# A change to a kernel

A Trainium2 kernel in raw Bass. Each change is traced through the code before it is run; then its result is given, and at the end why.

## The inputs

From the reference program:

~~~python
D_MODEL = 1024
BATCH = 1
SEQ = 256
DEPTH = 2
CHUNK = 64
Q_BLOCK = 128
MEM_LEN = 256
A_HEADS = 8
A_HEAD_DIM = 64
A_LEFT_CHUNKS = 8
A_BAND = (A_LEFT_CHUNKS + 1) * CHUNK
A_REL_MIN = -(CHUNK - 1)
A_REL_MAX = 256
A_REL_SIZE = A_REL_MAX - A_REL_MIN + 1
B_HEADS = 8
B_Q_LORA = 384
B_KV_LORA = 256
B_NOPE = 64
B_ROPE = 32
B_V = 64
ROPE_BASE = 10000.0
C_HEADS = 8
C_HEAD_DIM = 64
N_BRANCHES = 3
BRANCH_WIDTH = 512
A_COLS = 3 * A_HEADS * A_HEAD_DIM
B_COLS = B_Q_LORA + B_KV_LORA + B_ROPE
C_COLS = 3 * C_HEADS * C_HEAD_DIM
GATE_COLS = N_BRANCHES * D_MODEL
IN_COLS = A_COLS + B_COLS + C_COLS + C_HEADS + GATE_COLS
XA_HEADS = 4
XA_HEAD_DIM = 128
FFN_HIDDEN = ((8 * D_MODEL // 3 + 255) // 256) * 256
LN_EPS = 1e-5
RMS_EPS = 1e-6
CTX_LEN = 256
GRID_W = 64
A_WIDTH = 512
A_GROUPS = 4
CHUNK_2 = 128
B_QK_DIM = 64
B_V_DIM = 2 * B_QK_DIM
B_WIDTH = B_HEADS * B_V_DIM
QK_COLS = 2 * B_HEADS * B_QK_DIM
ROPE_THETA = 10000.0
C_WIDTH = 512
CONV_W = 3
N_BRANCH = 3
A_U = 0
def setup_inputs(seed=0):
    out = dict(first_inputs(seed))
    for name, value in second_inputs(seed + 1).items():
        if name != "x":
            out[name + "_2"] = value
    return out
def setup_inputs(seed=0):
    import zlib
    import numpy as np
    out = dict(_drawn_inputs(seed))
    spreads = {}
    factors = {'b_gate': 8.0,
     'b_q_norm': 8.0,
     'b_kv_norm': 8.0,
     'norm1_g_2': 4.497,
     'norm2_g_2': 18.791,
     'sgu_ln_g_2': 49.944,
     'sgu_b_2': 49.648,
     'q_norm_g_2': 29.551,
     'k_norm_g_2': 34.774,
     'lam_q1_2': 3.299,
     'lam_k1_2': 200.0,
     'lam_q2_2': 6.346,
     'lam_k2_2': 200.0,
     'subln_g_2': 200.0,
     'ffn_conv_b_2': 20.447}
    for name, (base, spread) in spreads.items():
        noise = np.random.default_rng([zlib.crc32(name.encode()), seed]).standard_normal(out[name].shape)
        drawn = base * np.exp(spread * noise) if base else spread * noise
        out[name] = __import__('jax').numpy.asarray(drawn.astype(out[name].dtype))
    for name, factor in factors.items():
        out[name] = (out[name] * factor).astype(out[name].dtype)
    return out
~~~

## The kernel

This version passes the check below. Parts that the changes do not touch are left out, as marked.

~~~python
from collections import Counter
from contextlib import ExitStack, contextmanager
import concourse.bass as bass
from concourse import mybir
F32, F32R, I32, BF16 = mybir.dt.float32, mybir.dt.float32r, mybir.dt.int32, mybir.dt.bfloat16
ALU, ACT, AX = mybir.AluOpType, mybir.ActivationFunctionType, mybir.AxisListType
P, D, T, L = 128, 1024, 256, 2
KD = D // P
CH = 512
SLOTS, UNIT = 4, 1024
FFN = 2816
NCH = FFN // 256
# ... lines 13 to 17 left out
QL, KVL, NH = 384, 256, 8
# ... lines 19 to 21 left out
P2 = dict(norm1=0, norm2=8, sgu_g=16, q_g=20, k_g=21, sub_g=22, conv=23, ffn_conv=35, ada_b=211)
NP2 = 259
# ... lines 24 to 38 left out
    def next(self, sem, n=1, view=""):
        self.seen[(sem.name, view)] += n
        return self.value((sem.name, view))
    def ahead(self, sem, n=1, view=""):
        value = self.next(sem, n, view)
        self.seen[(sem.name, view)] -= n
        return value
    def skip(self, sem, n=1, view=""):
        self.seen[(sem.name, view)] += n
    @contextmanager
    def loop(self, count):
        me = (self.name, self.n)
        self.n += 1
        before = Counter(self.seen)
        with self.eng.Fori(0, count) as i:
            self.loops.append((i, self.strides.get(me, {})))
            yield i
            self.loops.pop()
        per = {k: v - before[k] for k, v in self.seen.items() if v != before[k]}
        self.found[me] = per
        for k, v in per.items():
            self.seen[k] = before[k] + v * count
def at(start, n):
    return slice(start, start + n) if isinstance(start, int) else bass.ds(start, n)
def build(nc, a, strides):
    found = {}
    with ExitStack() as ctx:
        def sb(name, words, dt=F32, parts=P):
            return ctx.enter_context(nc.sbuf_tensor(name, [parts, words], dt))
        x = sb("x", KD * T)
        in_hi, in_lo = sb("in_hi", KD * T, F32R), sb("in_lo", KD * T, F32R)
        Z = sb("Z", 72 * T)
        br_hi, br_lo = sb("br_hi", 16 * T, F32R), sb("br_lo", 16 * T, F32R)
        raw = [sb(f"raw{i}", UNIT) for i in range(SLOTS)]
# ... lines 73 to 75 left out
        probs = sb("probs", 4 * CH)
        ytok = sb("ytok", 2 * T)
        c1, c2 = sb("c1", NC1), sb("c2", NC2 + 4)
        cosE, sinE = sb("cosE", T), sb("sinE", T)
        par1_all, par1 = sb("par1_all", L * NP1), sb("par1", NP1)
        par2_all, par2 = sb("par2_all", L * NP2), sb("par2", NP2)
        mods_all, mod = sb("mods_all", L * 48 * 2), sb("mod", 48)
        mscale = sb("mscale", 16)
        silc = sb("silc", 16)
        small = sb("small", 256)
# ... lines 86 to 90 left out
        lin = ctx.enter_context(nc.psum_tensor("lin", [P, 2, 2 * CH], F32))
        aux = ctx.enter_context(nc.psum_tensor("aux", [P, 4, CH], F32))
        def sem(name):
            return ctx.enter_context(nc.semaphore(name))
        raw_free = sem("raw_free")
        hi_ready = sem("hi_ready")
        lo_ready = sem("lo_ready")
        units_used = sem("units_used")
        x_ready = sem("x_ready")
        x_hi = sem("x_hi")
        inputs_ready = sem("inputs_ready")
# ... lines 102 to 109 left out
        proj_ready = sem("proj_ready")
# ... lines 111 to 158 left out
        yb_norm = sem("yb_norm")
        yb_trans = sem("yb_trans")
        yb_hi = sem("yb_hi")
# ... lines 162 to 167 stand in the diff
        c_landed = sem("c_landed")
        pos_landed = sem("pos_landed")
        zconst_landed = sem("zconst_landed")
        rope_ang = sem("rope_ang")
        rope_sin = sem("rope_sin")
        setup_done = sem("setup_done")
        landed = [ctx.enter_context(nc.semaphore(f"landed{i}")) for i in range(SLOTS)]
        lin_free = [ctx.enter_context(nc.semaphore(f"lin_free{i}")) for i in range(2)]
        def zt(i, n=1):
            return Z[:, i * T:(i + n) * T]
# ... lines 178 to 188 left out
        def chunk_units(unit, view, k, kn, kper, c, width=CH):
            for j in range(0, kn, kper):
                unit(view[:, at(k + j, kper), at(c, width)])
# ... lines 192 to 194 left out
        def ffn_units(unit, loop, gu, down, l):
# ... lines 196 to 204 left out
                down_pair(2 * i)
                gate_up(2 * i + 2)
                down_pair(2 * i + 1)
# ... lines 208 to 214 stand in the diff
            chunk_units(unit, w_in1, k, KD, 2, B_COL)
            chunk_units(unit, w_in1, k, KD, 4, B_COL + CH, 160)
            for j in range(3):
                chunk_units(unit, w_in1, k, KD, 2, C_COL + j * CH)
            chunk_units(unit, w_in1, k, KD, 4, F_COL, NH)
            for j in range(4):
# ... lines 221 to 226 stand in the diff
                    chunk_units(unit, w_in1, k, KD, 2, d * CH + (GATE_COL + n * D))
                    chunk_units(unit, wbr, l * 12 + n * 4, 4, 1, d * CH)
            wide_units(unit, kview(a["w_mix_out"]), k, KD)
            for j in range(2):
                chunk_units(unit, kview(a["xa_w_kv"]), k, KD, 2, j * CH)
            chunk_units(unit, kview(a["xa_w_q"]), k, KD, 2, 0)
            wide_units(unit, kview(a["xa_w_o"]), l * 4, 4)
            ffn_units(unit, loop, gu1, kview(a["ffn_w_down"]), l)
        def second_units(unit, loop, l):
# ... lines 236 to 242 left out
            with loop(2) as d:
                for n, (k0, kn, kper) in enumerate(br):
                    chunk_units(unit, w_in2, k, KD, 2, d * CH + (GATE2_COL + n * D))
                    chunk_units(unit, mix, l * 24 + k0, kn, kper, d * CH)
            wide_units(unit, mix, l * 24, KD)
            ffn_units(unit, loop, gu2, kview(a["ffn_down_2"]), l)
# ... lines 249 to 270 stand in the diff
            def load(src):
                slot = n[0] % SLOTS
                n[0] += 1
                dst = raw[slot][:, 0:src.free_size()].rearrange("p (k c) -> p k c", k=src.shape[1])
                sp.dma_start(dst, src).then_inc(landed[slot], 16)
            ada = kview(a["ada_w_2"])
            def load_ada(src):
# ... lines 278 to 303 stand in the diff
                n[0] += 1
# ... lines 305 to 311 stand in the diff
            n = [0]
            ident, ones = c1[:, 0:128], c1[:, 128:256]
            def tile(buf, i, n=1):
                return buf[:, i * T:(i + n) * T]
# ... lines 316 to 321 stand in the diff
                pe.matmul(out, wh, xh, start=start, stop=False, skip_group_check=True)
                pe.matmul(out, wh, xl, start=False, stop=False, skip_group_check=True)
                return pe.matmul(out, wl, xh, start=False, stop=stop, skip_group_check=True)
            def feature_chunk(p, kn, kper, base=0, src=None, width=CH, tiles=((0, P), (P, P), (2 * P, P), (3 * P, P))):
                xh, xl = src or (in_hi, in_lo)
                pe.wait_ge(lin_free[p], t.next(lin_free[p]))
                for k0 in range(0, kn, kper):
# ... lines 329 to 334 left out
                    mm.then_inc(units_used, 1)
# ... lines 336 to 339 left out
            def token_chunk(p, src=None):
                xh, xl = src or (in_hi, in_lo)
                pe.wait_ge(lin_free[p], t.next(lin_free[p]))
# ... lines 343 to 366 left out
            def ffn():
# ... lines 368 to 370 left out
                def down(hp):
                    pe.wait_ge(hid_lo, t.next(hid_lo))
                    for k in range(2):
# ... lines 374 to 378 left out
                        mm.then_inc(units_used, 1)
# ... lines 380 to 386 left out
                for k in range(2):
                    for half in range(2):
# ... lines 389 to 393 left out
                        mm.then_inc(units_used, 1)
            def merge(bases, kns, ready, n):
                with t.loop(2):
                    for br in range(3):
                        feature_chunk(0, KD, 2)
# ... lines 399 to 405 stand in the diff
                        pe.wait_ge(bias_landed, t.ahead(bias_landed, 32))
                        pe.wait_ge(rope_done, t.ahead(rope_done))
                        pe.wait_ge(ftok_read, t.ahead(ftok_read))
                    pe.wait_ge(staged, t.next(staged))
                    for s in range(2):
                        for tt in range(2):
                            out = aux[:, s, tt * T:(tt + 1) * T]
                            mm = pe.matmul(out, q_st[0:rows, s * T + tt * P:s * T + (tt + 1) * P],
                                           k_st[0:rows, s * 2 * T:s * 2 * T + T], start=True, stop=not rel)
                            if rel:
                                mm = pe.matmul(out, c1[:, C1["flip"]:C1["flip"] + P],
# ... lines 417 to 422 stand in the diff
                        pe.wait_ge(exp_done, t.next(exp_done))
                        for tt in range(2):
                            for kt in range(2):
# ... lines 426 to 431 stand in the diff
                    values(pair, 1, vbase, dv)
                    pe.wait_ge(y_tok_ready, t.next(y_tok_ready))
                    w = 2 * dv // P
# ... lines 435 to 448 left out
            def first_layer():
                pe.wait_ge(inputs_ready, t.next(inputs_ready))
# ... lines 451 to 502 left out
                pe.wait_ge(lin_free[0], t.next(lin_free[0]))
                pe.wait_ge(lin_free[1], t.next(lin_free[1]))
# ... lines 505 to 523 left out
                head_pairs(4, 64, 8, 64, True)
                t.skip(bias_landed, 32)
                t.skip(rope_done)
# ... lines 527 to 532 stand in the diff
                pe.wait_ge(inputs_ready, t.next(inputs_ready))
                feature_chunk(1, KD, 2, 0, (br_hi, br_lo))
                feature_mean(aux[:, 3, 0:T], x, resid_ready, mean_ready)
                token_chunk(0, (br_hi, br_lo))
# ... lines 537 to 543 stand in the diff
                feature_mean(aux[:, 3, T:2 * T], zt(32, 8), sq_ready, var_ready)
                pe.wait_ge(inputs_ready, t.next(inputs_ready))
                ffn()
                feature_mean(lin[:, 0, 0:T], x, resid_ready, mean_ready)
                feature_mean(lin[:, 0, T:2 * T], zt(32, 8), sq_ready, var_ready)
            def qk_norm_tiles(rotate):
                with t.loop(4):
                    pe.wait_ge(qk_sq, t.next(qk_sq))
                    pe.matmul(aux[:, 2, :], c2[:, C2["blk"]:C2["blk"] + P], probs[:, 0:CH],
                              start=True, stop=True).then_inc(qk_ss, 1)
                    if rotate:
                        pe.wait_ge(qk_norm, t.next(qk_norm))
                        pe.matmul(aux[:, 3, :], c2[:, C2["perm"]:C2["perm"] + P], probs[:, CH:2 * CH],
                                  start=True, stop=True).then_inc(qk_swap, 1)
# ... lines 558 to 578 left out
            def second_layer(kts, rotate):
# ... lines 580 to 591 left out
                pe.wait_ge(lin_free[1], t.next(lin_free[1]))
# ... lines 593 to 602 left out
                pe.wait_ge(lin_free[0], t.next(lin_free[0]))
                pe.wait_ge(lin_free[1], t.next(lin_free[1]))
# ... lines 605 to 611 left out
                pe.wait_ge(inputs_ready, t.next(inputs_ready))
                wide(KD, (in_hi, in_lo))
                feature_mean(aux[:, 3, 0:T], zt(0, 8), sq_ready, var_ready)
                pe.wait_ge(inputs_ready, t.next(inputs_ready))
# ... lines 616 to 637 stand in the diff
            feature_chunk(0, KD, 2)
            feature_chunk(1, KD, 2)
# ... lines 640 to 649 stand in the diff
        def _(act):
            t = Count(act, "act", strides, found)
            n = [0]
            def hi_parts(count):
                for _ in range(count):
                    slot = n[0] % SLOTS
                    n[0] += 1
                    act.wait_ge(landed[slot], t.next(landed[slot], 16))
                    act.wait_ge(units_used, t.next(units_used))
                    act.activation(whi[slot][:, :], raw[slot][:, :], ACT.Copy).then_inc(hi_ready, 1)
            def chunk_done(units):
                hi_parts(units)
                act.wait_ge(units_used, t.next(units_used, units, "done"))
# ... lines 663 to 665 left out
            def evacuate(p, units, dst, src=None, func=ACT.Copy):
                chunk_done(units)
                act.activation(dst, lin[:, p, :] if src is None else src, func).then_inc(lin_free[p], 1)
            def input_hi(dst, src):
                act.wait_ge(x_ready, t.next(x_ready))
                act.activation(dst, src, ACT.Copy).then_inc(x_hi, 1)
            def root(dst, src, done, scale, e):
                act.activation(dst, src, ACT.Sqrt, bias=eps[0:dst.shape[0], e:e + 1], scale=scale).then_inc(done, 1)
# ... lines 674 to 680 left out
            def head_pairs(pairs, masked):
                with t.loop(pairs):
                    for s in range(2):
                        act.wait_ge(maxed, t.next(maxed))
                        for tt in range(2):
                            c, o = 2 * s + tt, slice(s * CH + tt * T, s * CH + (tt + 1) * T)
                            act.activation(probs[:, o], probs[:, o] if masked else aux[:, s, tt * T:(tt + 1) * T], ACT.Exp,
                                           bias=small[:, 132 + c:133 + c], accum_out=small[:, 136 + c:137 + c])
                        act.drain().then_inc(exp_done, 1)
                    for s in range(2):
                        act.wait_ge(trans_done, t.next(trans_done))
                        act.activation(probs[:, (2 + s) * CH:(3 + s) * CH], aux[:, 2, :], ACT.Copy).then_inc(pt_ready, 1)
            def gates(bias):
                with t.loop(2):
                    if bias:
                        act.wait_ge(gate_bias, t.next(gate_bias))
                    for br in range(3):
                        chunk_done(4)
                        if bias:
                            for j in range(4):
                                i = act.activation(zt(4 * br + j), lin[:, 0, j * T:(j + 1) * T], ACT.Sigmoid,
                                                   bias=gbias[:, 4 * br + j:4 * br + j + 1])
# ... lines 703 to 724 left out
            def first_layer(l):
                for tt in range(2):
                    src = a["rel"][at(l * NH, NH), :]
                    win = bass.AP(src.tensor, src.offset + (129 - tt * P), [[1, P], [2 * T, NH], [1, T]])
                    act.dma_start(zt(50 + tt * NH, NH).rearrange("p (h t) -> p h t", h=NH), win).then_inc(bias_landed, 16)
# ... lines 730 to 746 left out
                act.activation(small[:, 64:80], small[:, 48:64], ACT.Exp, scale=-1.0)
                act.drain()
                act.activation(small[:, 80:96], small[:, 64:80], ACT.Ln, bias=eps[:, 2:3]).then_inc(f_log, 1)
                for half in range(2):
# ... lines 751 to 757 stand in the diff
                                   ACT.Copy).then_inc(lin_free[0], 1)
# ... lines 759 to 764 stand in the diff
                act.wait_ge(mem_landed, t.next(mem_landed, 16))
                act.activation(br_hi[:, 0:8 * T], zt(20, 8), ACT.Copy).then_inc(x_hi, 1)
# ... lines 767 to 772 left out
                act.drain().then_inc(proj_ready, 1)
# ... lines 774 to 788 left out
            def qk_norm_tiles(first):
                with t.loop(4) as i:
                    act.activation(probs[:, 0:CH], zdyn(i * 2 + first, 2), ACT.Square).then_inc(qk_sq, 1)
                    act.wait_ge(qk_ss, t.next(qk_ss))
                    root(q_st[:, :], aux[:, 2, :], qk_std, 1.0 / 64, 1)
                    act.wait_ge(qk_done, t.next(qk_done))
# ... lines 795 to 797 left out
            def diff_heads(kts):
                with t.loop(4):
                    for s in range(2):
                        for tt in range(2):
                            act.wait_ge(maxed, t.next(maxed))
                            for m in range(2):
                                act.activation(probs[:, m * CH:m * CH + kts * P], aux[:, m, 0:kts * P], ACT.Exp,
                                               bias=small[:, 132 + m:133 + m], accum_out=small[:, 136 + m:137 + m])
# ... lines 806 to 809 left out
            def second_layer(l, kts, rotate):
# ... lines 811 to 825 left out
                act.drain().then_inc(proj_ready, 1)
# ... lines 827 to 836 left out
                act.activation(small[:, 176:192], small[:, 160:176], ACT.Sqrt, scale=2.0 ** -16).then_inc(yb_std, 1)
                act.wait_ge(yb_trans, t.next(yb_trans))
                act.activation(br_hi[:, 4 * T:12 * T], lin[:, :, :].rearrange("p a b -> p (a b)"), ACT.Copy,
                               scale=small[:, 20:21]).then_inc(yb_hi, 1)
# ... lines 841 to 847 left out
                act.wait_ge(resid2, t.next(resid2))
            for p in range(2):
# ... lines 850 to 861 stand in the diff
            evacuate(1, 4, zt(20, 4))
            evacuate(0, 4, zt(24, 4))
            evacuate(1, 4, zt(28, 4))
# ... lines 865 to 879 stand in the diff
        def _(dve):
            t = Count(dve, "dve", strides, found)
            settle = dve.drain
            def copy(dst, src):
                return dve.tensor_scalar(dst, src, 1.0, None, ALU.mult)
            def tt_(dst, a0, b0, op):
                return dve.tensor_tensor(dst, a0, b0, op)
            def skip(units):
                t.skip(units_used, units)
            def chunk_done(units):
                dve.wait_ge(units_used, t.next(units_used, units))
            def input_lo(dst, src, hi):
                dve.wait_ge(x_hi, t.next(x_hi))
                tt_(dst, src, hi.bitcast(F32), ALU.subtract).then_inc(inputs_ready, 1)
            def split(dst, src):
                hi, lo = dst
                settle().then_inc(x_ready, 1)
                input_lo(lo, src, hi)
            def pair(hi, lo, i, k):
                return hi[:, i * T:(i + k) * T], lo[:, i * T:(i + k) * T]
            linear_in = pair(in_hi, in_lo, 0, KD)
            def residual(units, src):
                chunk_done(units)
                for p in range(2):
                    xs = x[:, p * 4 * T:(p + 1) * 4 * T]
                    if src is None:
                        dve.scalar_tensor_tensor(xs, xs, ALPHA, lin[:, p, :], ALU.mult, ALU.add).then_inc(lin_free[p], 1)
# ... lines 907 to 909 left out
            def layer_norm(g, b, mean):
                dve.wait_ge(mean_ready, t.next(mean_ready))
                tt_(three(x[:, :], KD), three(x[:, :], KD), over(mean, KD), ALU.subtract).then_inc(centred, 1)
# ... lines 913 to 917 left out
                for k in range(KD):
                    xs = x[:, k * T:(k + 1) * T]
                    dve.tensor_scalar(xs, xs, par1[:, g + k:g + k + 1], par1[:, b + k:b + k + 1], ALU.mult, ALU.add)
# ... lines 921 to 927 stand in the diff
                    last.then_inc(staged, 1)
                    for s in range(2):
                        dve.wait_ge(scores_done, t.next(scores_done))
                        scores, src = probs[:, s * CH:(s + 1) * CH], aux[:, s, :]
                        if mask:
                            mask(i, s, scores, src)
                            settle()
                            src = scores
                        dve.tensor_reduce(small[:, 128 + 2 * s:130 + 2 * s], three(src, 2), AX.X, ALU.max)
                        settle()
                        dve.tensor_scalar(small[:, 132 + 2 * s:134 + 2 * s], small[:, 128 + 2 * s:130 + 2 * s], -1.0, None,
                                          ALU.mult).then_inc(maxed, 1)
                    dve.wait_ge(exp_done, t.next(exp_done, 2))
                    dve.reciprocal(small[:, 140:144], small[:, 136:140])
                    settle()
                    dve.wait_ge(pv_done, t.next(pv_done, 2))
                    for s in range(2):
                        last = tt_(three(ytok[:, :], 2)[:, :, s * dv:(s + 1) * dv],
                                   three(aux[:, 3, s * 2 * dv:(s + 1) * 2 * dv], 2),
                                   small[:, 140 + 2 * s:142 + 2 * s].unsqueeze(2).to_broadcast([P, 2, dv]), ALU.mult)
                    last.then_inc(y_tok_ready, 1)
                    dve.wait_ge(y_trans_done, t.next(y_trans_done))
                    w = 2 * dv // P
                    hi, lo = (b[:, at(i * (w * T) + y * T, w * T)] for b in (br_hi, br_lo))
# ... lines 952 to 957 stand in the diff
                    return stage_half(kd, i + k, s, 1.0)
                return stage
            def stage_latent(i, s, qd, kd):
                dve.tensor_scalar(qd[0:96, :], zdyn(i * 2 + (18 + s), 1, 0, 96), 96 ** -0.5, None, ALU.mult)
                return copy(kd[0:96, :], zdyn(i * 2 + (26 + s), 1, 0, 96))
            def stage_memory(i, s, qd, kd):
                dve.wait_ge(proj_ready, t.ahead(proj_ready))
# ... lines 965 to 967 left out
            def mask_chunks(i, s, dst, src):
                tt_(dst, src, chunk_mask, ALU.add)
            def mask_forget(i, s, dst, src):
                bias = three(zt(50, 16), 2)[:, :, at(i * (2 * T) + s * T, T)]
                tt_(three(dst, 2), three(src, 2), bias, ALU.subtract)
            def merge(acc, tmp):
                with t.loop(2) as d:
                    if acc == 40:
                        copy(gbias[:, :], par1[:, at(d * 12 + P1["b_gate"], 12)]).then_inc(gate_bias, 1)
                    out = zdyn(d * 4 + acc, 4)
                    for br in range(3):
                        dve.wait_ge(gates_ready, t.next(gates_ready))
                        chunk_done(8)
                        tt_(out if br == 0 else zt(tmp, 4), lin[:, 1, :], zt(4 * br, 4), ALU.mult).then_inc(lin_free[1], 1)
# ... lines 982 to 986 left out
            def ffn(conv):
                def hidden(p, units, j):
                    if conv:
# ... lines 990 to 1003 left out
                        for c in range(4):
                            last = dve.scalar_tensor_tensor(o[c][:, 0:T - 1], u[c][:, 1:T], w[c][:, 2:3], o[c][:, 0:T - 1],
# ... lines 1006 to 1027 left out
            def first_layer(l):
# ... lines 1029 to 1045 left out
                tt_(av, v, nv, ALU.max).then_inc(f_abs, 1)
# ... lines 1047 to 1049 left out
                tt_(lf, small[:, 208:224], ln, ALU.subtract).then_inc(logf_ready, 1)
                dve.wait_ge(f_bc, t.next(f_bc))
                copy(small[:, 112:128], aux[:, 3, 0:16]).then_inc(ftok_read, 1)
                dve.wait_ge(rope_swap, t.next(rope_swap))
                dve.wait_ge(proj_ready, t.next(proj_ready))
# ... lines 1055 to 1058 left out
                tt_(kr, probs[64:96, 0:T], probs[64:96, T:2 * T], ALU.add).then_inc(rope_done, 1)
                settle()
                dve.tensor_scalar(three(Z[64:96, 26 * T:34 * T], NH), over(kr, NH, 32), 1.0, None, ALU.mult)
                with t.loop(4) as i:
                    q = zdyn(i * 2 + 18, 2, 0, 96)
                    tt_(three(probs[0:96, CH:2 * CH], 2), three(q, 2), over(cosE[0:96, :], 2, 96), ALU.mult)
                    dve.wait_ge(rope_swap, t.next(rope_swap))
                    tt_(three(probs[0:96, 0:CH], 2), three(aux[0:96, 2, :], 2), over(sinE[0:96, :], 2, 96), ALU.mult)
# ... lines 1067 to 1083 stand in the diff
                residual(8, None)
                layer_norm(P1["ln_mix_g"], P1["ln_mix_b"], aux[:, 3, 0:T])
                head_pairs(2, stage_memory, P, None, 0)
                t.skip(proj_ready)
# ... lines 1088 to 1092 left out
            def layer_params(l, stream):
                copy(par2[:, :], par2_all[:, at(l * NP2, NP2)])
                copy(mod[:, :], mods_all[:, :].rearrange("p (t s) -> p t s", s=2)[:, at(l * 48, 48), stream])
                settle()
                for i, (sc, g) in enumerate(((8, P2["norm1"]), (32, P2["norm2"]))):
                    dve.scalar_tensor_tensor(mscale[:, 8 * i:8 * i + 8], mod[:, sc:sc + 8], 1.0, par2[:, g:g + 8],
                                             ALU.add, ALU.mult)
                settle()
            def rms_modulate(i, shift):
                dve.wait_ge(std_ready, t.next(std_ready))
                dve.reciprocal(q_st[:, 0:T], q_st[:, 0:T])
                settle()
                tt_(three(zt(8, 8), KD), three(x[:, :], KD), over(q_st[:, 0:T], KD), ALU.mult)
                settle()
                for k in range(KD):
                    dve.tensor_scalar(zt(8 + k), zt(8 + k), mscale[:, 8 * i + k:8 * i + k + 1], mod[:, shift + k:shift + k + 1],
                                      ALU.mult, ALU.add)
                split(linear_in, zt(8, 8))
# ... lines 1111 to 1119 left out
            def qk_norm_tiles(first, gain, rotate):
                g = par2[:, gain:gain + 1]
                cos, sin = c2[:, C2["cos"]:C2["cos"] + T], c2[:, C2["sin"]:C2["sin"] + T]
                with t.loop(4) as i:
                    z = zdyn(i * 2 + first, 2)
                    dve.wait_ge(qk_std, t.next(qk_std))
                    dve.reciprocal(q_st[:, :], q_st[:, :])
                    settle()
                    if not rotate:
                        dve.scalar_tensor_tensor(z, z, g, q_st[:, :], ALU.mult, ALU.mult)
                    else:
                        qn, sw = probs[:, CH:2 * CH], probs[:, 2 * CH:3 * CH]
                        dve.scalar_tensor_tensor(qn, z, g, q_st[:, :], ALU.mult, ALU.mult).then_inc(qk_norm, 1)
                        settle()
                        dve.wait_ge(qk_swap, t.next(qk_swap))
                        tt_(three(sw, 2), three(aux[:, 3, :], 2), over(sin, 2), ALU.mult)
                        tt_(three(qn, 2), three(qn, 2), over(cos, 2), ALU.mult)
                        settle()
                        tt_(z, qn, sw, ALU.add)
                    settle().then_inc(qk_done, 1)
            def diff_heads(kts):
                ratio = small[:, 144:146]
                with t.loop(4) as i:
                    if kts == 4:
                        dve.wait_ge(kv_landed, t.ahead(kv_landed, 16))
                    for s in range(2):
                        for m in range(2):
                            stage_half(q_st[:, m * T:(m + 1) * T], i + (8 + 4 * m), s, 64 ** -0.5)
                            last = stage_half(k_st[:, m * CH:m * CH + T], i + (16 + 4 * m), s, 1.0)
                            if kts == 4:
                                last = stage_half(k_st[:, m * CH + T:(m + 1) * CH], i + (44 + 4 * m), s, 1.0)
# ... lines 1151 to 1169 left out
            def second_layer(l, stream, kts, rotate):
# ... lines 1171 to 1209 left out
                for tt in range(2):
                    vt = zt(4 + 2 * tt, 2)
                    last = dve.tensor_scalar(vt, vt, small[:, 40 + 2 * tt:41 + 2 * tt], small[:, 14 + tt:15 + tt],
# ... lines 1213 to 1216 left out
                for g in range(4):
                    last = dve.scalar_tensor_tensor(three(zt(4 + g), 2), three(lin[:, 1, g * T:(g + 1) * T], 2),
# ... lines 1219 to 1226 left out
                qk_norm_tiles(16, P2["k_g"], rotate)
# ... lines 1228 to 1248 left out
                tt_(y, y, r.unsqueeze(2).to_broadcast([P, 16, P]), ALU.mult).then_inc(yb_norm, 1)
                dve.wait_ge(yb_hi, t.next(yb_hi))
                for p in range(2):
                    o = slice((4 + 4 * p) * T, (8 + 4 * p) * T)
                    dve.scalar_tensor_tensor(br_lo[:, o], lin[:, p, :], small[:, 20:21], br_hi[:, o].bitcast(F32),
                                             ALU.mult, ALU.subtract).then_inc(lin_free[p], 1)
                settle().then_inc(inputs_ready, 1)
# ... lines 1256 to 1266 left out
            dve.sem_inc(y_lo_done, 1)
            t.skip(units_used, SLOTS)
            t.skip(raw_free, SLOTS)
# ... lines 1270 to 1289 stand in the diff
            settle()
            dve.tensor_scalar(ang, ang, c1[0:96, C1["invf"]:C1["invf"] + 1], None, ALU.mult)
# ... lines 1292 to 1295 left out
            def wrapped(src, quarter, table):
# ... lines 1297 to 1309 left out
                dve.tensor_scalar(r, r, -3.1415925, None, ALU.max).then_inc(rope_ang, 1)
                dve.wait_ge(rope_sin, t.next(rope_sin))
# ... lines 1312 to 1322 stand in the diff
    return found
def tiles(v):
    return v.reshape(v.shape[:-1] + (-1, P)).swapaxes(-1, -2)
def shape_constants():
    import numpy as np
    i = np.arange(P)
    c1 = np.zeros((P, NC1), np.float32)
# ... lines 1330 to 1338 left out
    c1[64:96, C1["invf"]] = np.tile(invf, 2)
# ... lines 1340 to 1357 left out
def kernel(**inputs):
# ... lines 1359 to 1364 left out
    c1, cz, c2 = shape_constants()
# ... lines 1366 to 1372 left out
    par2 = np.concatenate([tiles(v["norm1_g_2"]), tiles(v["norm2_g_2"]), tiles(v["sgu_ln_g_2"])] + twice
                          + [tiles(v["subln_g_2"]), conv, taps, tiles(v["ada_b_2"])], -1)
    rel = np.zeros((L * NH, 2 * T), np.float32)
    rel[:, :v["a_rel_bias"].shape[-1]] = v["a_rel_bias"].reshape(L * NH, -1)[:, ::-1]
    data = dict(
        x_t=feature_major(v["x"]), ctx_t=feature_major(v["ctx_2"]), mem_t=feature_major(v["mem"]),
        positions=v["positions"], const1=c1, const_z=cz, const2=c2,
        par1=par1.transpose(1, 0, 2).reshape(P, L * NP1), par2=par2.transpose(1, 0, 2).reshape(P, L * NP2),
        c_pair=np.stack([tiles(v["c_2"][0]), tiles(v["c_ctx_2"])], -1).reshape(P, 2 * KD),
# ... lines 1382 to 1391 left out
    def program(strides):
        nc = bacc.Bacc("TRN2", target_bir_lowering=False, num_devices=1)
# ... lines 1394 to 1399 stand in the diff
    nc, _ = program(strides)
    r = run(nc, [{f"in_{n}": np.ascontiguousarray(w) for n, w in data.items()}], core_ids=[0])
    out = np.asarray(r.results[0]["out_x"])
    return out.reshape(P, KD, T).transpose(2, 1, 0).reshape(1, T, D)
~~~

## The check

Each version is built for the chip and then run in the instruction-level simulator with its race detector on. The run must end, and the outputs must be finite and agree with the reference within bounds. A version can fail by a data race, a semaphore race, a deadlock, NaN or inf, wrong values, a read of memory that it has not written, or a refusal by the build. The simulator fills memory that was never written with NaN and refuses most reads of bytes that still belong to an earlier tile.

## Change 1, to the kernel above

~~~diff
--- before.py
+++ after.py
@@ -162,6 +162,8 @@
         out_ready = sem("out_ready")
         out_sent = sem("out_sent")
         x_landed = sem("x_landed")
+        x_done = sem("x_done")
+        x_stored = sem("x_stored")
         const_landed = sem("const_landed")
         par_landed = sem("par_landed")
         bf_landed = sem("bf_landed")
@@ -208,7 +210,7 @@
             for k in range(2):
                 for half in range(2):
                     unit(down[:, at(l * (2 * NCH) + 2 * (NCH - 1) + k, 1), half * CH:(half + 1) * CH])
-        def first_units(unit, loop, l):
+        def first_units(unit, loop, l, modulation):
             k = l * KD
             for j in range(3):
                 chunk_units(unit, w_in1, k, KD, 2, A_COL + j * CH)
@@ -221,6 +223,7 @@
                 unit(kview(a["b_w_uq"])[:, at(l * 3, 3), j * 192:(j + 1) * 192])
             for j in range(4):
                 unit(kview(a["b_w_ukv"])[:, at(l * 2, 2), j * 256:(j + 1) * 256])
+            modulation(l)
             wbr = kview(a["w_branch"])
             with loop(2) as d:
                 for n in range(3):
@@ -249,22 +252,22 @@
         def context_kv_units(unit, l):
             for j in range(4):
                 chunk_units(unit, w_in2, l * KD, KD, 2, QK_COL + 2 * CH + j * CH)
-        def all_units(unit, loop):
+        def all_units(unit, loop, modulation):
+            with loop(L) as l:
+                first_units(unit, loop, l, modulation)
             second_units(unit, loop, 0)
             context_kv_units(unit, 1)
-            with loop(L) as l:
-                first_units(unit, loop, l)
             with loop(L) as l:
                 second_units(unit, loop, l)
             for _ in range(SLOTS):
                 unit(w_in2[:, 0:2, 0:CH])
-        ADA_UNITS = L * 12 * 4
+        ADA_UNITS = 3 * 4 * 4
         @block.sync
         def _(sp):
             t = Count(sp, "sp", strides, found)
-            for dst, src, sem in ((silc[:, :], a["c_pair"], c_landed), (par2_all[:, :], a["par2"], par_landed),
+            for dst, src, sem in ((x[:, :], a["x_t"], x_landed), (silc[:, :], a["c_pair"], c_landed), (par2_all[:, :], a["par2"], par_landed),
                                   (par1_all[:, :], a["par1"], par_landed), (c2[:, :], a["const2"], const_landed),
-                                  (c1[:, :], a["const1"], const_landed), (x[:, :], a["ctx_t"], x_landed)):
+                                  (c1[:, :], a["const1"], const_landed)):
                 sp.dma_start(dst, src).then_inc(sem, 16)
             sp.dma_start(bforget[:, :], a["b_forget"].unsqueeze(0).to_broadcast([P, L * NH])).then_inc(bf_landed, 16)
             n = [0]
@@ -278,26 +281,25 @@
                 sp.wait_ge(raw_free, t.next(raw_free))
                 sp.wait_ge(raw_free, 1)
                 load(src)
-            for l in range(L):
-                with t.loop(12) as j:
-                    chunk_units(load_ada, ada, l * KD, KD, 2, j * CH)
-            first = [SLOTS]
+            def load_modulation(l):
+                sp.wait_ge(lo_ready, t.next(lo_ready, SLOTS))
+                sp.wait_ge(lo_ready, 1)
+                chunk_units(load, ada, l * KD, KD, 2, 0)
+                t.skip(raw_free, SLOTS)
+                with t.loop(11) as j:
+                    chunk_units(load_ada, ada, l * KD, KD, 2, j * CH + CH)
             def load_weight(src):
-                if first[0]:
-                    first[0] -= 1
-                    sp.wait_ge(raw_free, t.next(raw_free))
-                else:
-                    sp.wait_ge(lo_ready, t.next(lo_ready))
-                    sp.wait_ge(lo_ready, 1)
+                sp.wait_ge(lo_ready, t.next(lo_ready))
+                sp.wait_ge(lo_ready, 1)
                 load(src)
-            all_units(load_weight, t.loop)
+            all_units(load_weight, t.loop, load_modulation)
             sp.wait_ge(out_ready, t.next(out_ready))
             sp.dma_start(a["out"], x[:, :]).then_inc(out_sent, 16)
             sp.wait_ge(out_sent, t.next(out_sent, 16))
         @block.gpsimd
         def _(pool):
             t = Count(pool, "pool", strides, found)
-            pool.wait_ge(raw_free, SLOTS + ADA_UNITS)
+            pool.sem_inc(lo_ready, SLOTS)
             n = [0]
             def lo_part(src):
                 slot = n[0] % SLOTS
@@ -305,7 +307,13 @@
                 pool.wait_ge(hi_ready, t.next(hi_ready))
                 pool.tensor_tensor(wlo[slot][:, :], raw[slot][:, :], whi[slot][:, :].bitcast(F32),
                                    ALU.subtract).then_inc(lo_ready, 1)
-            all_units(lo_part, t.loop)
+            def pass_slots(l):
+                t.skip(raw_free, ADA_UNITS - SLOTS)
+                for _ in range(SLOTS):
+                    pool.wait_ge(raw_free, t.next(raw_free))
+                    pool.sem_inc(lo_ready, 1)
+            t.skip(raw_free, SLOTS)
+            all_units(lo_part, t.loop, pass_slots)
         @block.tensor
         def _(pe):
             t = Count(pe, "pe", strides, found)
@@ -316,6 +324,7 @@
             def next_unit():
                 slot = n[0] % SLOTS
                 n[0] += 1
+                t.skip(landed[slot], 16)
                 pe.wait_ge(lo_ready, t.next(lo_ready))
                 return whi[slot], wlo[slot]
             def product(out, wh, wl, xh, xl, start, stop):
@@ -399,7 +408,20 @@
                         if br == 0:
                             pe.wait_ge(ready, t.ahead(ready, n))
                         feature_chunk(1, kns[br], kns[br] // 4, bases[br], (br_hi, br_lo))
-            def head_pairs(pairs, rows, vbase, dv, rel=False):
+            def modulation(units):
+                if units[0] == 0:
+                    pe.wait_ge(lin_free[0], t.next(lin_free[0]))
+                for u in units:
+                    slot = n[0] % SLOTS
+                    n[0] += 1
+                    pe.wait_ge(landed[slot], t.next(landed[slot], 16))
+                    for k in (2 * u, 2 * u + 1):
+                        for j in range(4):
+                            c = (k - 2 * u) * CH + j * P
+                            mm = pe.matmul(lin[:, 0, 2 * j:2 * j + 2], raw[slot][:, c:c + P], silc[:, 2 * k:2 * k + 2],
+                                           start=(k == 0 and j == 0), stop=(k == KD - 1), skip_group_check=True)
+                    mm.then_inc(raw_free, 1)
+            def head_pairs(pairs, rows, vbase, dv, rel=False, mod=True):
                 with t.loop(pairs) as pair:
                     pe.wait_ge(y_lo_done, t.next(y_lo_done))
                     if rel:
@@ -417,6 +439,8 @@
                                                Z[:, at(pair * (2 * T) + (50 * T + tt * NH * T + s * T), T)],
                                                start=False, stop=True)
                         mm.then_inc(scores_done, 1)
+                    if mod:
+                        modulation((0, 1))
                     for s in range(2):
                         if s == 1:
                             pe.wait_ge(pt_ready, t.next(pt_ready))
@@ -426,6 +450,8 @@
                                 mm = pe.transpose(aux[:, 2, kt * T + tt * P:kt * T + (tt + 1) * P],
                                                   probs[:, s * CH + tt * T + kt * P:s * CH + tt * T + (kt + 1) * P], ident)
                         mm.then_inc(trans_done, 1)
+                        if mod and s == 0:
+                            modulation((2, 3))
                         if s == 1:
                             values(pair, 0, vbase, dv)
                     pe.wait_ge(pt_ready, t.next(pt_ready))
@@ -527,6 +553,7 @@
                 t.skip(ftok_read)
                 head_pairs(4, 96, 34, 64)
                 head_pairs(4, 64, 46, 64)
+                t.skip(lo_ready, SLOTS)
                 merge((0, 4, 8), (4, 4, 4), y_lo_done, 1)
                 pe.wait_ge(inputs_ready, t.next(inputs_ready))
                 wide(KD, (in_hi, in_lo))
@@ -537,7 +564,7 @@
                 feature_mean(aux[:, 3, T:2 * T], zt(32, 8), sq_ready, var_ready)
                 pe.wait_ge(inputs_ready, t.next(inputs_ready))
                 feature_chunk(1, KD, 2)
-                head_pairs(2, P, 28, P)
+                head_pairs(2, P, 28, P, mod=False)
                 pe.wait_ge(y_lo_done, t.ahead(y_lo_done))
                 wide(4, (br_hi, br_lo))
                 feature_mean(aux[:, 3, 0:T], x, resid_ready, mean_ready)
@@ -616,22 +643,14 @@
                 ffn()
             pe.sem_inc(raw_free, SLOTS)
             pe.sem_inc(units_used, SLOTS)
+            t.skip(lo_ready, SLOTS)
             pe.wait_ge(setup_done, t.next(setup_done))
             pe.wait_ge(const_landed, t.next(const_landed, 32))
             pe.wait_ge(silu_c, t.next(silu_c))
-            for l in range(L):
-                with t.loop(12):
-                    pe.wait_ge(lin_free[0], t.next(lin_free[0]))
-                    for k0 in range(0, KD, 2):
-                        slot = n[0] % SLOTS
-                        n[0] += 1
-                        pe.wait_ge(landed[slot], t.next(landed[slot], 16))
-                        for k in range(k0, k0 + 2):
-                            for j in range(4):
-                                c = (k - k0) * CH + j * P
-                                mm = pe.matmul(lin[:, 0, 2 * j:2 * j + 2], raw[slot][:, c:c + P], silc[:, 2 * k:2 * k + 2],
-                                               start=(k == 0 and j == 0), stop=(k == KD - 1), skip_group_check=True)
-                        mm.then_inc(raw_free, 1)
+            pe.wait_ge(zconst_landed, t.next(zconst_landed, 16))
+            with t.loop(L):
+                first_layer()
+            t.skip(inputs_ready)
             second_layer(2, False)
             feature_mean(aux[:, 3, 0:T], zt(0, 8), sq_ready, var_ready)
             pe.wait_ge(inputs_ready, t.next(inputs_ready))
@@ -640,10 +659,6 @@
             token_chunk(0)
             token_chunk(1)
             qk_norm_tiles(False)
-            pe.wait_ge(zconst_landed, t.next(zconst_landed, 16))
-            with t.loop(L):
-                first_layer()
-            t.skip(inputs_ready)
             with t.loop(L):
                 second_layer(4, True)
         @block.scalar
@@ -751,7 +766,7 @@
                     p = 1 - half
                     evacuate(p, 2, Z[0:96, (18 + 4 * half) * T:(22 + 4 * half) * T], lin[0:96, p, :])
                 for half in range(2):
-                    chunk_done(2)
+                    act.wait_ge(units_used, t.next(units_used, 2, "done"))
                     act.activation(Z[0:64, (26 + 4 * half) * T:(30 + 4 * half) * T], lin[0:64, 1, :],
                                    ACT.Copy).then_inc(lin_free[1], 1)
                     act.activation(three2(zt(34, 4))[:, :, half * T:(half + 1) * T], three2(lin[:, 0, :])[:, :, 0:T],
@@ -759,6 +774,9 @@
                 act.drain().then_inc(proj_ready, 1)
                 for _ in range(3):
                     head_pairs(4, True)
+                for sl in range(SLOTS):
+                    t.skip(landed[sl], 16 * ADA_UNITS // SLOTS)
+                hi_parts(SLOTS)
                 act.dma_start(zt(20, 8), a["mem_t"]).then_inc(mem_landed, 16)
                 gates(True)
                 input_hi(in_hi[:, :], zt(40, 8))
@@ -850,12 +868,22 @@
                 act.sem_inc(lin_free[p], 1)
             act.wait_ge(c_landed, t.next(c_landed, 16))
             act.activation(silc[:, :], silc[:, :], ACT.Silu).then_inc(silu_c, 1)
-            for sl in range(SLOTS):
-                t.skip(landed[sl], 16 * ADA_UNITS // SLOTS)
             t.skip(units_used, SLOTS, "done")
+            act.dma_start(zt(66, 4), a["const_z"]).then_inc(zconst_landed, 16)
+            act.dma_start(ytok[0:96, 0:T].bitcast(I32), a["positions"].to_broadcast([96, T])).then_inc(pos_landed, 16)
             act.wait_ge(setup_done, t.next(setup_done))
+            input_hi(in_hi[:, :], x[:, :])
             hi_parts(SLOTS)
-            act.wait_ge(x_landed, t.next(x_landed, 16))
+            for table in (sinE, cosE):
+                act.wait_ge(rope_ang, t.next(rope_ang))
+                act.activation(table[0:96, :], probs[0:96, 0:T], ACT.Sin).then_inc(rope_sin, 1)
+            with t.loop(L) as l:
+                first_layer(l)
+            act.wait_ge(x_done, t.next(x_done))
+            act.dma_start(a["x_store"], x[:, :]).then_inc(x_stored, 16)
+            act.wait_ge(x_stored, t.next(x_stored, 16))
+            act.dma_start(x[:, :], a["ctx_t"]).then_inc(x_landed, 16)
+            act.wait_ge(x_landed, t.next(x_landed, 32))
             second_layer(0, 2, False)
             rms_squares()
             evacuate(0, 4, zt(16, 4))
@@ -865,15 +893,8 @@
             act.drain().then_inc(proj_ready, 1)
             qk_norm_tiles(16)
             store_kv(1)
-            act.dma_start(x[:, :], a["x_t"]).then_inc(x_landed, 16)
-            act.dma_start(zt(66, 4), a["const_z"]).then_inc(zconst_landed, 16)
-            act.dma_start(ytok[0:96, 0:T].bitcast(I32), a["positions"].to_broadcast([96, T])).then_inc(pos_landed, 16)
-            for _ in range(2):
-                act.wait_ge(rope_ang, t.next(rope_ang))
-                act.activation(sinE[0:96, :] if _ == 0 else cosE[0:96, :], probs[0:96, 0:T], ACT.Sin).then_inc(rope_sin, 1)
-            input_hi(in_hi[:, :], x[:, :])
-            with t.loop(L) as l:
-                first_layer(l)
+            act.dma_start(x[:, :], a["x_store"]).then_inc(x_landed, 16)
+            act.wait_ge(x_landed, t.next(x_landed, 16))
             with t.loop(L) as l:
                 second_layer(l, 4, True)
         @block.vector
@@ -921,7 +942,7 @@
                 split(linear_in, x[:, :])
             def stage_half(dst, tile, s, scale):
                 return dve.tensor_scalar(dst[0:64, :], zdyn(tile, 1, 64 * s, 64 * s + 64), scale, None, ALU.mult)
-            def head_pairs(pairs, stage, dv, mask, y):
+            def head_pairs(pairs, stage, dv, mask, y, mods=None):
                 with t.loop(pairs) as i:
                     for s in range(2):
                         last = stage(i, s, q_st[:, s * T:(s + 1) * T], k_st[:, s * 2 * T:s * 2 * T + T])
@@ -952,6 +973,13 @@
                     copy(hi, aux[:, 0, 0:w * T])
                     settle()
                     tt_(lo, aux[:, 0, 0:w * T], hi.bitcast(F32), ALU.subtract).then_inc(y_lo_done, 1)
+                    if mods:
+                        l, part = mods
+                        dve.wait_ge(raw_free, t.next(raw_free, 4))
+                        bias = par2_all[:, at(i * 4 + (l * NP2 + (P2["ada_b"] + part * 16)), 4)]
+                        tt_(mods_all[:, at(i * 8 + (l * 96 + part * 32), 8)].rearrange("p (t s) -> p t s", s=2),
+                            lin[:, 0, 0:8].rearrange("p (t s) -> p t s", s=2),
+                            bias.unsqueeze(2).to_broadcast([P, 4, 2]), ALU.add).then_inc(lin_free[0], 1)
             def stage_paired(q, k):
                 def stage(i, s, qd, kd):
                     stage_half(qd, i + q, s, 64 ** -0.5)
@@ -1067,17 +1095,18 @@
                     settle()
                     tt_(q, probs[0:96, 0:CH], probs[0:96, CH:2 * CH], ALU.add).then_inc(rope_done, 1)
                     settle()
-                head_pairs(4, stage_paired(0, 4), 64, mask_chunks, 0)
-                head_pairs(4, stage_latent, 64, mask_chunks, 4)
+                copy(zt(12, 4), lin[:, 0, :]).then_inc(lin_free[0], 1)
+                copy(zt(16, 2), lin[:, 1, 0:2 * T])
+                copy(zt(70, 2), lin[:, 1, 2 * T:4 * T]).then_inc(lin_free[1], 1)
+                head_pairs(4, stage_paired(0, 4), 64, mask_chunks, 0, (l, 0))
+                head_pairs(4, stage_latent, 64, mask_chunks, 4, (l, 1))
                 for tt in range(2):
                     for h in range(NH):
-                        fk = lin[:, h // 4, (h % 4) * T:(h % 4 + 1) * T]
-                        last = dve.scalar_tensor_tensor(zt(50 + tt * NH + h), fk, small[:, 112 + tt * NH + h:113 + tt * NH + h],
+                        fk = zt(12 + h if h < 6 else 64 + h)
+                        dve.scalar_tensor_tensor(zt(50 + tt * NH + h), fk, small[:, 112 + tt * NH + h:113 + tt * NH + h],
                                                         zt(68 + tt), ALU.subtract, ALU.subtract)
-                        if tt == 1 and h % 4 == 3:
-                            last.then_inc(lin_free[h // 4], 1)
-                settle()
-                head_pairs(4, stage_paired(38, 42), 64, mask_forget, 8)
+                settle()
+                head_pairs(4, stage_paired(38, 42), 64, mask_forget, 8, (l, 2))
                 skip(40)
                 merge(40, 36)
                 input_lo(br_lo[:, 0:8 * T], zt(20, 8), br_hi[:, 0:8 * T])
@@ -1270,20 +1299,8 @@
             dve.wait_ge(par_landed, t.next(par_landed, 32))
             dve.wait_ge(bf_landed, t.next(bf_landed, 16))
             dve.wait_ge(const_landed, t.next(const_landed, 32))
-            for l in range(L):
-                with t.loop(12) as j:
-                    dve.wait_ge(raw_free, t.next(raw_free, 4))
-                    b = par2_all[:, at(j * 4 + (l * NP2 + P2["ada_b"]), 4)].unsqueeze(2).to_broadcast([P, 4, 2])
-                    tt_(mods_all[:, at(j * 8 + l * 96, 8)].rearrange("p (t s) -> p t s", s=2),
-                        lin[:, 0, 0:8].rearrange("p (t s) -> p t s", s=2), b, ALU.add).then_inc(lin_free[0], 1)
-            settle()
             dve.wait_ge(x_landed, t.next(x_landed, 16))
-            second_layer(0, 1, 2, False)
-            layer_params(1, 1)
-            rms_modulate(0, 0)
-            skip(16)
-            dve.wait_ge(proj_ready, t.next(proj_ready))
-            qk_norm_tiles(16, P2["k_g"], False)
+            split(linear_in, x[:, :])
             dve.wait_ge(pos_landed, t.next(pos_landed, 16))
             ang, turns, r = probs[0:96, T:2 * T], probs[0:96, 2 * T:3 * T], probs[0:96, 0:T]
             dve.tensor_copy(ang, ytok[0:96, 0:T].bitcast(I32))
@@ -1312,11 +1329,18 @@
             wrapped(ang, 0.0, sinE)
             dve.tensor_scalar(sinE[0:96, :], sinE[0:96, :], c1[0:96, C1["sign"]:C1["sign"] + 1], None, ALU.mult)
             wrapped(ang, 0.25, cosE)
-            dve.wait_ge(x_landed, t.next(x_landed, 16))
             dve.wait_ge(zconst_landed, t.next(zconst_landed, 16))
-            split(linear_in, x[:, :])
             with t.loop(L) as l:
                 first_layer(l)
+            settle().then_inc(x_done, 1)
+            dve.wait_ge(x_landed, t.next(x_landed, 16))
+            second_layer(0, 1, 2, False)
+            layer_params(1, 1)
+            rms_modulate(0, 0)
+            skip(16)
+            dve.wait_ge(proj_ready, t.next(proj_ready))
+            qk_norm_tiles(16, P2["k_g"], False)
+            dve.wait_ge(x_landed, t.next(x_landed, 16))
             with t.loop(L) as l:
                 second_layer(l, 0, 4, True)
             settle().then_inc(out_ready, 1)
@@ -1394,6 +1418,7 @@
         args = {n: nc.dram_tensor(f"in_{n}", w.shape, mybir.dt.from_np(w.dtype), kind="ExternalInput").ap()
                 for n, w in data.items()}
         args["out"] = nc.dram_tensor("out_x", (P, KD * T), F32, kind="ExternalOutput").ap()
+        args["x_store"] = nc.dram_tensor("x_store", (P, KD * T), F32, kind="Internal").ap()
         args["kv_store"] = nc.dram_tensor("kv_store", (L * P, 16 * T), F32, kind="Internal").ap()
         return nc, build(nc, args, strides)
     strides = program({})[1]
~~~

### Trace

1. The diff, hunk by hunk.
 - Two semaphores appear, `x_done` and `x_stored`.
 - `first_units` calls `modulation(l)` between the `b_w_ukv` units and the gate units.
 - `all_units` runs the first layers, then the context pass, then the second layers.
 - SP loads `x_t` first. The ada loads move into `load_modulation`, and every weight load now waits on `lo_ready`.
 - Pool pre-increments `lo_ready` by 4 and gains `pass_slots`.
 - PE `next_unit` skips `landed`. `modulation` writes `lin[:, 0, 0:8]` inside three `head_pairs` loops.
 - ACT holds back 4 `hi_parts` around the heads, and stores, replaces and restores `x`.
 - DVE copies the forget sums out of `lin` into Z tiles 12-17 and 70-71. It adds the ada bias per pair into `mods_all`.
 - A DRAM tensor `x_store` appears.

2. Weight slots before modulation. Pool's `sem_inc(lo_ready, SLOTS)` gives 4. SP load k waits for k, so loads 1 to 4 pass and load 5 needs the low part of unit 1. That low part follows the high part, so both readers of `raw[0]` are done. PE skips 4, so unit 1 waits for 5, which is its own low part. The shift agrees on all three engines.

3. Does SP overwrite a raw slot at modulation? With N units before it, SP has waited up to N. `t.next(lo_ready, SLOTS)` waits for N+4, which is the initial 4 plus all N low parts. All four slots are then free, and the four first ada loads need no more. SP skips 4 of `raw_free`, and load 5 waits for 5. PE's initial `sem_inc` gives 4, so 5 means ada unit 1 is finished. The last ada load, number 48, waits for 48, so unit 44 is finished. In the second layer the first waits are 53 and up against a base of 52. This holds.

4. Return to weights. Pool skips 4 and then 44, and waits for 49, 50, 51 and 52, adding one to `lo_ready` after each. SP's next loads wait for N+5 to N+8, one per finished ada unit 45 to 48. Since 48 is a multiple of 4, slot order continues. PE's extra `t.skip(lo_ready, SLOTS)` before `merge` makes its next unit wait for N+9, the first gate unit's own low part. All `lo_ready` increments come from Pool. The `raw_free` waits imply that the earlier low parts had completed, so no sequencer increment passes an older one.

5. Does ACT convert an ada slot by mistake? ACT runs four units ahead. The last four units before modulation are the `b_w_ukv` ones. Their two chunks now use a plain wait on `(units_used, 2, "done")`, so no prefetch crosses the boundary. After three head loops ACT skips `16 * 48 // 4 = 192` on each `landed`, then does `hi_parts(SLOTS)` on the gate units. PE skips 16 per weight unit and waits 16 per ada unit, giving the same totals.

6. PSUM and `lin_free[0]`. `lin[:, 0, 0:8]` is in the first lin bank, and the heads use `aux`. PE waits for `lin_free[0]` once per pair, when `units[0] == 0`. The first grant is the DVE copy `copy(zt(12, 4), lin[:, 0, :]).then_inc(lin_free[0], 1)`, and each later one is the bias add of the previous pair. There are 1 + 12 grants per layer, against 12 modulation waits plus the gate chunk's wait. Only k=0, j=0 has `start`. The Trainium skill's PSUM page says that this clears bits over the bank, and later first writes overwrite, so the other columns are right.

7. Can this deadlock? DVE's `raw_free` wait for pair 0 is 8, reached when PE has issued units (0,1) and (2,3), both before the pair's `y_trans_done`. Pair 1's modulation waits for that add, and DVE needs nothing further from PE for it. ACT needs only `maxed` and the transposes. SP's ada loads need only earlier units. No cycle closes.

8. Are the forget sums ready and their new home free? DVE's last wait before the copies is `rope_swap` in its loop of four. PE waits for both `lin_free` and then runs lines 505-523, left out, where sums and swaps are issued. The old read came later, after two head loops, so this order rests on unseen lines. DVE consumes `f_bc` before the swaps, which suits sums issued before swaps. Matmuls complete in order, so this would be enough. Printed uses include: A queries and keys 0-7, A values 8-11, latent 18-37, C 38-49, bias 50-65, constants 66-69. Tiles 12-16 appear to be the low-rank projections, whose users precede `proj_ready`, which DVE has waited for. Heads 0-5 read tiles 12-17 and heads 6-7 read 70-71, as the copies place them.

9. The modulation index. Part and pair give chunk `4*part + i`. The bias starts at `l*259 + 211 + part*16 + i*4`, and the output at `l*96 + part*32 + i*8`. SP sends chunk 0 and then `j*CH + CH` for j=0..10. The last is chunk 11, matching part 2, i=3. `par2_all` was waited for at setup. `layer_params` runs after `settle().then_inc(x_done, 1)`.

10. The x exchange. `x_landed` reaches 16, 32 and 48; DVE waits for each, ACT for 32 and 48. The store starts after `x_done`, which drains DVE. ACT waits for `x_stored` before loading the context, so a late reader or a half-stored row is excluded. ACT's reload follows `qk_norm_tiles(16)`, whose `qk_done` follows DVE's context use of `x`. The first split follows the first `x_landed` wait, and ACT's `input_hi` follows `x_ready`.

11. The first layer now runs on fresh memory. ACT reads whole raw slots while some units are narrow. The first twelve units are A units of 2x512 = 1024 words, so all four slots are full before a 640- or 32-word unit. A chunks fill all of `lin` first. Rope rows are printed as 0:96 or 64:96, and the wide tables cover 0:96. Some swap operands are in left-out lines, so a NaN there cannot be tested.

12. Other transitions. Unit order on PE (first, context, KV, second) equals `all_units`. The trailing `inputs_ready` is still skipped after the first-layer loop. Const and position loads precede every user of their tiles.

13. Forecast. The counters close on every trip tested. The riskiest new access is the early copy of `lin` into tiles 12-17 and 70-71. The `rope_swap` waits plus in-order matmuls most plausibly order it, and `lin_free` returns the bank. A pass is expected, with a race or NaN in unseen lines as the residue.

Verdict before the run: it passes the check (chance of passing: 77 in 100).

### Result

The version passed the check.

## Why change 1 passed

A near version failed with a data race:

~~~text
RaceCondition: Single-core race (core 0)
WRITE(raw0) without proper synchronization with prior op READ(raw0) which is Pool instruction #66, but this WRITE is only synchronized with Pool instructions through #65. The current op is SDMA packets on HWDGE queue of SP (qSPDynamicHW) engines 0,1,2,3,4,5,6,7,8,9,10,11,12,13,14,15 (#119 on engine 0).
Prior Instruction I-3412 :  PL TensorTensor wait:S[hi_ready]>=R[Pool_tmp_3409] out=[dt.float32r@wlo0_set:[[1024, 128], [1, 1024]]] in=[dt.float32@raw0_set:[[1024, 128], [1, 1024]], dt.float32@whi0_set:[[1024, 128], [1, 1024]]] op=AluOpType.subtract  update:S[lo_ready]++1
[cut]
~~~

From that version to this one:

~~~diff
--- before.py
+++ after.py
@@ -282,22 +282,14 @@
                 sp.wait_ge(raw_free, 1)
                 load(src)
-            after_modulation = [0]
             def load_modulation(l):
-                for _ in range(SLOTS):
-                    sp.wait_ge(lo_ready, t.next(lo_ready))
+                sp.wait_ge(lo_ready, t.next(lo_ready, SLOTS))
                 sp.wait_ge(lo_ready, 1)
-                for part in range(3):
-                    with t.loop(4) as j:
-                        chunk_units(load_ada, ada, l * KD, KD, 2, j * CH + part * 4 * CH)
-                after_modulation[0] = SLOTS
+                chunk_units(load, ada, l * KD, KD, 2, 0)
+                t.skip(raw_free, SLOTS)
+                with t.loop(11) as j:
+                    chunk_units(load_ada, ada, l * KD, KD, 2, j * CH + CH)
             def load_weight(src):
-                if after_modulation[0]:
-                    k = SLOTS + 1 - after_modulation[0]
-                    after_modulation[0] -= 1
-                    sp.wait_ge(raw_free, t.ahead(raw_free, k))
-                    sp.wait_ge(raw_free, 1)
-                else:
-                    sp.wait_ge(lo_ready, t.next(lo_ready))
-                    sp.wait_ge(lo_ready, 1)
+                sp.wait_ge(lo_ready, t.next(lo_ready))
+                sp.wait_ge(lo_ready, 1)
                 load(src)
             all_units(load_weight, t.loop, load_modulation)
@@ -316,5 +308,11 @@
                 pool.tensor_tensor(wlo[slot][:, :], raw[slot][:, :], whi[slot][:, :].bitcast(F32),
                                    ALU.subtract).then_inc(lo_ready, 1)
-            all_units(lo_part, t.loop, lambda l: None)
+            def pass_slots(l):
+                t.skip(raw_free, ADA_UNITS - SLOTS)
+                for _ in range(SLOTS):
+                    pool.wait_ge(raw_free, t.next(raw_free))
+                    pool.sem_inc(lo_ready, 1)
+            t.skip(raw_free, SLOTS)
+            all_units(lo_part, t.loop, pass_slots)
         @block.tensor
         def _(pe):
@@ -556,4 +554,5 @@
                 head_pairs(4, 96, 34, 64)
                 head_pairs(4, 64, 46, 64)
+                t.skip(lo_ready, SLOTS)
                 merge((0, 4, 8), (4, 4, 4), y_lo_done, 1)
                 pe.wait_ge(inputs_ready, t.next(inputs_ready))
~~~

The riskiest place is the hand-back of the raw slots from modulation to the gate weights, because those weights sit inside `with loop(2) as d:`, whose body is traced once and repeated by the hardware loop.

In the near version a Python counter, `after_modulation`, sent the first four loads of that body to `raw_free` through `t.ahead`, which adds nothing to the trip count. The branch therefore repeats on trip 2, where the old `raw_free` value is already met. Only 20 of the 24 loads per trip wait on `lo_ready`, while Pool adds 24.

The message fits the first load of trip 2. By zero-based count, 7 setup loads + 40 weights + 48 ada units + 24 gate loads make it #119. The message does not name the trip, but the slot agrees: 112 slot loads come before it, a multiple of 4, so it writes `raw0`. The load before it had waited for the low part of gate unit 20. Slot `raw0` still belonged to gate unit 21, the next Pool read, hence #66 against #65.

Here every weight load runs `sp.wait_ge(lo_ready, t.next(lo_ready))`, so SP also counts 24. `pool.sem_inc(lo_ready, 1)` in `pass_slots` supplies the four values for the ada slots, and `t.skip(lo_ready, SLOTS)` keeps PE in step. The rule comes from the code: per-trip counts must match what the producer adds.

The trace in hindsight. The forecast was right. Step 4 decided it: the next loads wait for N+5 to N+8, with N = 40 in the first layer, and PE for N+9, which recounts correctly. It did not examine the second trip of the gate loop, where the near version broke; the uniform wait closes that too. 

Steps 8 and 11 rested on left-out lines: the order of the forget sums before the swaps, the owners of tiles 12-17, and the swap operands. The pass settles these doubts for the simulator only; no chip run is shown.

To carry over. When a build-time counter selects a wait inside a hardware loop traced once, check the second trip: the chosen branch repeats, and each semaphore's count per trip must equal what its producer adds.
